# A change to a kernel

A Trainium2 kernel in Tile. Each change is traced through the code before it is run; then its result is given, and at the end why.

## The inputs

From the reference program:

~~~python
D_MODEL = 2048
BATCH = 1
SEQ = 256
DEPTH = 1
CTX_LEN = 256
GRID_W = 64
ATTN_HEADS = 8
ATTN_HEAD_DIM = 64
ATTN_VALUE_DIM = 2 * ATTN_HEAD_DIM
ATTN_WIDTH = ATTN_HEADS * ATTN_VALUE_DIM
QK_WIDTH = 2 * ATTN_HEADS * ATTN_HEAD_DIM
ROPE_THETA = 10000.0
Q_BLOCK = 128
POOL_WINDOWS = (2, 4, 8, 16)
POOL_GROUPS = len(POOL_WINDOWS)
POOL_WIDTH = D_MODEL // 2
POOL_GROUP_DIM = POOL_WIDTH // POOL_GROUPS
N_BRANCHES = 2
D_FF = 4 * D_MODEL
EPS = 1e-6
Q_OFF = 0
K_OFF = Q_OFF + QK_WIDTH
V_OFF = K_OFF + QK_WIDTH
P_OFF = V_OFF + ATTN_WIDTH
G_OFF = P_OFF + POOL_WIDTH
IN_WIDTH = G_OFF + N_BRANCHES * D_MODEL
kernel_name = "hybrid_diffattn_pool_dit_layer"
_drawn_inputs = setup_inputs
def setup_inputs(seed: int = 0) -> dict:
    key = jax.random.key(seed)
    ks = jax.random.split(key, 24)
    f32 = jnp.float32
    def nrm(k, shape, scale):
        return jax.random.normal(k, shape, f32) * scale
    return {
        "x": nrm(ks[0], (BATCH, SEQ, D_MODEL), 1.0),
        "c": nrm(ks[1], (BATCH, D_MODEL), 1.0),
        "ctx": nrm(ks[2], (BATCH, CTX_LEN, D_MODEL), 1.0),
        "c_ctx": nrm(ks[3], (D_MODEL,), 1.0),
        "w_mod": nrm(ks[4], (DEPTH, D_MODEL, 6 * D_MODEL), D_MODEL ** -0.5),
        "b_mod": nrm(ks[5], (DEPTH, 6 * D_MODEL), 0.02),
        "norm_attn_w": 1.0 + nrm(ks[6], (DEPTH, D_MODEL), 0.1),
        "w_in": nrm(ks[7], (DEPTH, D_MODEL, IN_WIDTH), D_MODEL ** -0.5),
        "q_norm_w": 1.0 + nrm(ks[8], (DEPTH, ATTN_HEAD_DIM), 0.1),
        "k_norm_w": 1.0 + nrm(ks[9], (DEPTH, ATTN_HEAD_DIM), 0.1),
        "lambda_q1": nrm(ks[10], (DEPTH, ATTN_HEAD_DIM), 0.1),
        "lambda_k1": nrm(ks[11], (DEPTH, ATTN_HEAD_DIM), 0.1),
        "lambda_q2": nrm(ks[12], (DEPTH, ATTN_HEAD_DIM), 0.1),
        "lambda_k2": nrm(ks[13], (DEPTH, ATTN_HEAD_DIM), 0.1),
        "subln_w": 1.0 + nrm(ks[14], (DEPTH, ATTN_VALUE_DIM), 0.1),
        "pool_w": nrm(ks[15], (DEPTH, POOL_GROUPS, POOL_GROUP_DIM, POOL_GROUP_DIM), POOL_GROUP_DIM ** -0.5),
        "pool_scale": 1.0 + nrm(ks[16], (DEPTH, POOL_WIDTH), 0.1),
        "w_a_up": nrm(ks[17], (DEPTH, ATTN_WIDTH, D_MODEL), ATTN_WIDTH ** -0.5),
        "w_b_up": nrm(ks[18], (DEPTH, POOL_WIDTH, D_MODEL), POOL_WIDTH ** -0.5),
        "w_o": nrm(ks[19], (DEPTH, D_MODEL, D_MODEL), D_MODEL ** -0.5),
        "norm_mlp_w": 1.0 + nrm(ks[20], (DEPTH, D_MODEL), 0.1),
        "w_ff1": nrm(ks[21], (DEPTH, D_MODEL, D_FF), D_MODEL ** -0.5),
        "w_ff2": nrm(ks[22], (DEPTH, D_FF, D_MODEL), D_FF ** -0.5),
    }
def setup_inputs(seed=0):
    import zlib
    import numpy as np
    out = dict(_drawn_inputs(seed))
    spreads = {}
    factors = {'q_norm_w': 4.508,
     'k_norm_w': 3.719,
     'lambda_q1': 200.0,
     'lambda_q2': 158.096,
     'lambda_k2': 8.0}
    for name, (base, spread) in spreads.items():
        noise = np.random.default_rng([zlib.crc32(name.encode()), seed]).standard_normal(out[name].shape)
        drawn = base * np.exp(spread * noise) if base else spread * noise
        out[name] = __import__('jax').numpy.asarray(drawn.astype(out[name].dtype))
    for name, factor in factors.items():
        out[name] = (out[name] * factor).astype(out[name].dtype)
    return out
~~~

## The kernel

This version passes the check below. Lines that stand in the diff are not repeated here, as marked.

~~~python
# ... lines 1 to 5 stand in the diff
from concourse import mybir
from concourse._compat import with_exitstack
F32 = mybir.dt.float32
F32R = mybir.dt.float32r
AF = mybir.ActivationFunctionType
ALU = mybir.AluOpType
AX = mybir.AxisListType
P = 128
D = 2048
KT = D // P
T = 256
NH = 8
EPS = 1e-6
LAM0 = 0.8 - 0.6 * math.exp(0.0)
SQ_MAX = 3.39e38
SUM_MAX = 3.385e38
WINDOWS = (2, 4, 8, 16)
PRM = {}
_o = 0
for _n, _w in (("ident", 128), ("c", 16), ("cc", 16), ("bsa", 16), ("bca", 16), ("nw", 16),
               ("pscale", 8), ("subln", 1), ("edge", 60)):
    PRM[_n] = (_o, _o + _w)
    _o += _w
PRM_W = _o
PRQ = {}
_o = 0
for _n, _w in (("cos", 128), ("sin", 128), ("wq", 64), ("wk", 64), ("lq1", 64), ("lk1", 64),
               ("lq2", 64), ("lk2", 64)):
    PRQ[_n] = (_o, _o + _w)
    _o += _w
PRQ_W = _o
@with_exitstack
def layer(ctx: ExitStack, tc, a, out):
    nc = tc.nc
    pool = ctx.enter_context(tc.tile_pool(name="sb", bufs=1))
    psum = ctx.enter_context(tc.tile_pool(name="ps", bufs=8, space=bass.MemoryType.PSUM))
    act, vec, pe, gp = nc.scalar, nc.vector, nc.tensor, nc.gpsimd
    def bank(name):
        return psum.tile([P, 512], F32, tag="ps", name=name)
    def work(name, shape=None, dt=F32):
        return pool.tile(shape or [P, 512], dt, tag="w2", name=name, bufs=7)
    def s16(name, shape, dt=F32):
        return pool.tile(shape, dt, tag="s16", name=name, bufs=7)
    def s8(name, shape, dt=F32):
        return pool.tile(shape, dt, tag="s8", name=name, bufs=2)
    def small(name, n):
        return pool.tile([P, n], F32, tag="sm", name=name, bufs=12)
    def pairtile(name):
# ... lines 54 to 74 stand in the diff
        vec.tensor_sub(lo, src, hi.bitcast(F32))
    def mm3(o, l_hi, l_lo, r_hi, r_lo, start, stop):
# ... lines 77 to 85 stand in the diff
        vec.scalar_tensor_tensor(t, y, -0.5, y, ALU.mult, ALU.mult)
        vec.tensor_mul(t, t, v)
        vec.scalar_tensor_tensor(y, t, 1.5, y, ALU.add, ALU.mult)
        return y
    prm = pool.tile([P, PRM_W], F32, tag="prm", name="prm")
    prq = s8("prq", [P, PRQ_W])
# ... lines 92 to 100 stand in the diff
        return prm[:, lo:hi]
    def pq(name):
        lo, hi = PRQ[name]
        return prq[:, lo:hi]
    ident = pr("ident")
    ones = pool.tile([P, P], F32, tag="ones", name="ones")
    vec.memset(ones, 1.0)
    ebias = pool.tile([P, 1], F32, tag="ebias", name="ebias")
# ... lines 109 to 115 stand in the diff
    vec.memset(cv.bitcast(F32), 0.0)
    silk = sil.rearrange("p a k -> p k a")
    act.copy(cv[:, :, 0:2], silk)
    vec.tensor_sub(cv[:, :, 2:4], silk, cv[:, :, 0:2].bitcast(F32))
    b1 = small("b1", 16)
    vec.tensor_scalar(b1, pr("bca"), 1.0, None, ALU.add)
    tabs = pool.tile([P, 4, 2, 64], F32, tag="tabs", name="tabs")
    wkt = pool.tile([P, 64], F32, tag="wkt", name="wkt")
    vec.tensor_copy(wkt, pq("wk"))
    for i, w in enumerate(("wq", "wk")):
        wv = pq(w)
        for t in range(2):
            vec.tensor_mul(tabs[:, 2 * i, t, :], pq("cos")[:, t * 64:t * 64 + 64], wv)
            so = tabs[:, 2 * i + 1, t, :].rearrange("p (a b f) -> p a b f", a=2, b=2)
            si = pq("sin")[:, t * 64:t * 64 + 64].rearrange("p (a b f) -> p a b f", a=2, b=2)
            wr = wv.rearrange("p (a b f) -> p a b f", a=2, b=2)
            for b in range(2):
                vec.tensor_mul(so[:, :, b, :], si[:, :, b, :], wr[:, :, 1 - b, :])
    lm = work("lm", [P, 2, 64])
    lam2 = small("lam2", 2)
    for i in range(2):
        vec.tensor_mul(lm[:, i, :], pq(f"lq{i + 1}"), pq(f"lk{i + 1}"))
    vec.reduce_sum(lam2, lm, axis=AX.X)
    act.activation(lam2, lam2, AF.Exp)
    nlam = pool.tile([P, 1], F32, tag="nlam", name="nlam")
    vec.tensor_sub(nlam, lam2[:, 1:2], lam2[:, 0:1])
# ... lines 142 to 180 stand in the diff
        ms = small("ms", 16)
        act.copy(ms, pt[:, 0:16])
        m3 = ms.rearrange("p (i c) -> p i c", c=4)
        col = small("col", 8)
        c3 = col.rearrange("p (i c) -> p i c", c=2)
        vec.tensor_add(c3, m3[:, :, 0:2], m3[:, :, 2:4])
        ks = slice(2 * j, 2 * j + 2)
        vec.tensor_add(c3[:, 0:2, :], c3[:, 0:2, :], b1[:, ks].unsqueeze(2).broadcast_to([P, 2, 2]))
# ... lines 189 to 194 stand in the diff
                                  ALU.mult, ALU.add)
            k8 = (2 * j) % 8
            ht = h[j // 4]
            split(ht[:, 0, k8:k8 + 2, :], ht[:, 1, k8:k8 + 2, :], hw)
    def tokens(nt):
        return [(hL, 0), (hL, 1), (hC, 0), (hC, 1)][:nt]
# ... lines 201 to 216 stand in the diff
        act.activation(sq, ps, AF.Square)
        ss = small("qss", 8)
        vec.reduce_sum(ss, sq.rearrange("p (h d) -> p h d", d=64), axis=AX.X)
        vec.tensor_scalar(ss, ss, 1.0 / 64, EPS, ALU.mult, ALU.add)
        r = rsq(ss, 8)
        r3 = raw.rearrange("p (h d) -> p h d", d=64)
        vec.tensor_mul(r3, r3, r.unsqueeze(2).broadcast_to([P, 8, 64]))
        m1 = work("qm1")
        m3 = m1.rearrange("p (h d) -> p h d", d=64)
        if tt < 2:
            vec.tensor_mul(m3, r3, tabs[:, tab, tt, :].unsqueeze(1).broadcast_to([P, 8, 64]))
            m2 = work("qm2")
            for ax in range(2):
                for b in range(2):
                    o = ax * 32 + b * 16
                    i = ax * 32 + (1 - b) * 16
                    vec.tensor_mul(m2.rearrange("p (h d) -> p h d", d=64)[:, :, o:o + 16], r3[:, :, i:i + 16],
                                   tabs[:, tab + 1, tt, o:o + 16].unsqueeze(1).broadcast_to([P, 8, 16]))
# ... lines 235 to 259 stand in the diff
        for name in ("ga", "cm", "sm", "gm"):
            if name == "ga":
                dst, off = ga_bc, 0
            elif name == "gm":
                mods["gm"] = s8("gm_bc", [P, D])
                dst, off = mods["gm"], 0
            else:
                if "sb" not in mods:
                    mods["sb"] = s16("sb", [P, 2, D])
                dst, off = (mods["sb"][:, 0, :], 0) if name == "cm" else (mods["sb"][:, 1, :], 0)
            for half in range(2):
                acc = pool.tile([P, 1024], F32, tag="macc", name="macc", bufs=2)
                gp.memset(acc, 0.0)
                nc.gpsimd.dma_start(acc[0:1, :], a["b_" + name][half])
                for k in range(KT):
                    raw = raw_chunk(a["w_" + name][half, k])
                    vec.scalar_tensor_tensor(acc, raw, sil[:, 0, k:k + 1], acc, ALU.mult, ALU.add)
                    yield
                for q in range(2):
                    ps = bank("late")
                    pe.matmul(ps, ones, acc[:, q * 512:q * 512 + 512], start=True, stop=True)
                    o = dst[:, half * 1024 + q * 512:half * 1024 + q * 512 + 512]
                    if name == "cm":
                        wr = work("nmw")
                        nc.gpsimd.dma_start(wr, a["nmw"][2 * half + q])
                        vec.scalar_tensor_tensor(o, ps, 1.0, wr, ALU.add, ALU.mult)
                    else:
                        act.copy(o, ps)
    late[0] = late_gen()
# ... lines 289 to 308 stand in the diff
        pp, mx, sm = [], small("mx", 2), small("sm2", 2)
        bs = []
        for p in range(2):
            ps = bank("sc")
            sl = slice(64 * p, 64 * p + 64)
            pe.matmul(ps, qT[sl, h, qt * P:qt * P + P], kT[sl, h, :], start=True, stop=True)
            vec.reduce_max(mx[:, p:p + 1], ps, axis=AX.X)
            bs.append(ps)
        vec.tensor_scalar(mx, mx, -0.125, None, ALU.mult)
        for p in range(2):
            e = work("e")
            act.activation(e, bs[p], AF.Exp, bias=mx[:, p:p + 1], scale=0.125, accum_out=sm[:, p:p + 1])
            pp.append(e)
        r = small("rs", 2)
        vec.reciprocal(r, sm)
        vec.tensor_mul(r[:, 1:2], r[:, 1:2], nlam)
        vec.tensor_scalar(pp[1], pp[1], r[:, 1:2], None, ALU.mult)
        vec.scalar_tensor_tensor(pp[0], pp[0], r[:, 0:1], pp[1], ALU.mult, ALU.add)
        return pp[0]
    def a_transpose(h, qt, at):
        if qt == 0:
            aTs[h] = pool.tile([P, 4, T], F32, tag="aT", name="aT", bufs=2)
        pt = bank("aTp")
        for i in range(4):
            pe.transpose(pt[:, i * P:i * P + P], at[:, i * P:i * P + P], ident)
        act.copy(aTs[h][:, :, qt * P:qt * P + P], pt.rearrange("p (i t) -> p i t", t=P))
    def av(h):
        if h % 2 == 0:
            ob[h // 2] = bank("ob")
        ps = ob[h // 2]
        for kc in range(4):
            pe.matmul(ps[:, (h % 2) * T:(h % 2) * T + T], v[:, kc, h * P:h * P + P], aTs[h][:, kc, :],
                      start=(kc == 0), stop=(kc == 3))
        if h % 2 == 1:
            osb = work("osb")
            act.copy(osb, ps)
# ... lines 345 to 360 stand in the diff
        for u in units + [None]:
            cur = scores(*u) if u else None
            if prev is not None:
                (h, qt), at = prev
                a_transpose(h, qt, at)
# ... lines 366 to 390 stand in the diff
            s0 = 8 - w // 2
            n1 = w // 2 - 1
            e0 = PRM["edge"][0] + sum(x - 1 for x in WINDOWS[:g]) * 2
            for i in range(2):
                src, oth = work("za", [P, T + 16]), work("zb", [P, T + 16])
                gp.memset(src[:, 0:8], 0.0)
                gp.memset(src[:, T + 8:T + 16], 0.0)
                gp.tensor_copy(src[:, 8:T + 8], u[:, i, :])
                step, n = 1, T + 16
                while step < w:
                    n -= step
                    gp.tensor_add(oth[:, 0:n], src[:, 0:n], src[:, step:step + n])
                    src, oth = oth, src
                    step *= 2
                vec.tensor_mul(src[:, s0:s0 + w // 2], src[:, s0:s0 + w // 2], prm[:, e0:e0 + w // 2])
                if n1:
                    vec.tensor_mul(src[:, s0 + T - n1:s0 + T], src[:, s0 + T - n1:s0 + T],
                                   prm[:, e0 + w // 2:e0 + w // 2 + n1])
                vec.scalar_tensor_tensor(d[:, i * T:i * T + T], src[:, s0:s0 + T], 1.0 / w, u[:, i, :],
                                         ALU.mult, ALU.subtract)
# ... lines 411 to 505 stand in the diff
            vec.scalar_tensor_tensor(yt[:, t, fs], yt[:, t, fs], r2[:, t:t + 1], mods["sb"][:, 1, fs], ALU.mult, ALU.add)
            for kk in range(2):
                pe.transpose(pt[:, kk * T + t * P:kk * T + t * P + P],
                             yt[:, t, kp * T + kk * P:kp * T + kk * P + P], ident)
        k8 = (2 * kp) % 8
        ht = h2[kp // 4]
        split(ht[:, 0, k8:k8 + 2, :], ht[:, 1, k8:k8 + 2, :], pt.rearrange("p (a t) -> p a t", t=T))
    acc = s16("acc", [P, 2, D])
    acts = {}
# ... lines 515 to 521 stand in the diff
                mm3(o, hi[:, sl], lo[:, sl], act_slice(h2, k, 0), act_slice(h2, k, 1),
                    k == 0 and f % 2 == 0, k == KT - 1 and f % 2 == 1)
        at = pairtile("act")
        acts[b] = at
        for i in range(4):
            r = work("relu")
            act.activation(r, bs[i], AF.Relu)
            sq = work("rsq2")
            gp.tensor_mul(sq, r, r)
            split(at[:, 0, 2 * i:2 * i + 2, :], at[:, 1, 2 * i:2 * i + 2, :], sq.rearrange("p (a t) -> p a t", t=T))
    def ff2(b):
# ... lines 533 to 539 stand in the diff
                if b == 0:
                    act.copy(acc[:, t, gs], bs[t])
                elif b < 7:
                    vec.tensor_add(acc[:, t, gs], bs[t], acc[:, t, gs])
                else:
                    o = work("o")
                    vec.tensor_mul(o, bs[t], mods["gm"][:, gs])
                    vec.tensor_add(o, o, acc[:, t, gs])
                    nc.sync.dma_start(out[t * P:t * P + P, gs], o)
    ff1(0)
    for b in range(8):
        if b < 7:
            ff1(b + 1)
        else:
            for g in range(4):
                gs = slice(g * 512, g * 512 + 512)
                for t in range(2):
                    gp.tensor_mul(acc[:, t, gs], acc[:, t, gs], mods["gm"][:, gs])
                    gp.tensor_add(acc[:, t, gs], acc[:, t, gs], x1[:, t, gs])
        ff2(b)
def _xs(w):
    k, n = w.shape
    return w.reshape(k // 256, 2, P, n // 512, 512).transpose(3, 0, 2, 1, 4).reshape(n // 512, k // 256, P, 1024)
def _ws(w):
    k, n = w.shape
    return w.reshape(k // 1024, 8, P, n // P, P).transpose(3, 0, 2, 1, 4).reshape(n // P, k // 1024, P, 1024)
def _ko(w):
    k, n = w.shape
    return w.reshape(k // P, P, n // 1024, 1024).transpose(2, 0, 1, 3)
def _cols(v):
    return v.reshape(-1, P).T
def _layout(inp):
    f = {k: np.asarray(v) for k, v in inp.items()}
    m = {}
    def put(name, arr):
# ... lines 575 to 581 stand in the diff
        put("w_" + n, wm[:, chunk[n]].reshape(4, 4, P, 8, 256).transpose(3, 0, 2, 1, 4).reshape(8, 4, P, 1024))
    for n in ("ga", "cm", "sm", "gm"):
        put("w_" + n, _ko(wm[:, chunk[n]]))
        put("b_" + n, bm[chunk[n]].reshape(2, 1, 1024))
    put("nmw", np.broadcast_to(f["norm_mlp_w"][0].reshape(4, 1, 512), (4, P, 512)))
    wi = f["w_in"][0]
    put("w_q", _xs(wi[:, 0:1024]))
    put("w_k", _xs(wi[:, 1024:2048]))
    put("w_v", _xs(wi[:, 2048:3072]))
# ... lines 591 to 597 stand in the diff
    put("w_ff1", _ko(f["w_ff1"][0]))
    w2 = f["w_ff2"][0].reshape(8, 1024, D)
    put("w_ff2", np.stack([_xs(w2[b]) for b in range(8)]))
    edge = []
    t = np.arange(T)
    for w in WINDOWS:
        cnt = np.clip(t + w // 2, 0, T) - np.clip(t - w // 2, 0, T)
        e = np.float32(w) / cnt.astype(np.float32)
        ee = np.concatenate([e[:w // 2], e[T - (w // 2 - 1):] if w > 2 else e[:0]])
        edge.append(np.concatenate([ee, np.zeros(2 * (w - 1) - len(ee), np.float32)]))
    edge = np.concatenate(edge)
    pc = {"ident": np.eye(P, dtype=np.float32), "c": _cols(f["c"][0]), "cc": _cols(f["c_ctx"]),
          "bsa": _cols(bm[chunk["sa"]]), "bca": _cols(bm[chunk["ca"]]), "nw": _cols(f["norm_attn_w"][0]),
          "pscale": _cols(f["pool_scale"][0]), "subln": f["subln_w"][0][:, None],
          "edge": np.broadcast_to(edge, (P, len(edge)))}
    prm = np.zeros((P, PRM_W), np.float32)
    for n, v in pc.items():
        lo = PRM[n][0]
        prm[:, lo:lo + v.shape[1]] = v
    m["prm"] = prm
    inv = (np.float32(10000.0) ** (-np.arange(0, 32, 2, dtype=np.float32) / np.float32(32))).astype(np.float32)
    row = (t // 64).astype(np.float32)[:, None] * inv[None]
    col = (t % 64).astype(np.float32)[:, None] * inv[None]
    cos = np.concatenate([np.cos(row), np.cos(row), np.cos(col), np.cos(col)], 1)
    sin = np.concatenate([-np.sin(row), np.sin(row), -np.sin(col), np.sin(col)], 1)
    pc = {"cos": cos.reshape(2, P, 64).transpose(1, 0, 2).reshape(P, 128),
          "sin": sin.reshape(2, P, 64).transpose(1, 0, 2).reshape(P, 128),
          "wq": f["q_norm_w"], "wk": f["k_norm_w"], "lq1": f["lambda_q1"], "lk1": f["lambda_k1"],
          "lq2": f["lambda_q2"], "lk2": f["lambda_k2"]}
    prq = np.zeros((P, PRQ_W), np.float32)
    for n, v in pc.items():
        lo, hi = PRQ[n]
        prq[:, lo:hi] = np.broadcast_to(v, (P, hi - lo))
    m["prq"] = prq
    return m
def kernel(**inputs):
    import concourse.bacc as bacc
    from concourse.bass_utils import run_bass_kernel_spmd
    arrays = _layout(inputs)
    nc = bacc.Bacc("TRN2", target_bir_lowering=False, num_devices=1)
    aps = {n: nc.dram_tensor(f"in_{n}_dram", v.shape, mybir.dt.from_np(v.dtype), kind="ExternalInput").ap()
           for n, v in arrays.items()}
    out = nc.dram_tensor("out_0_dram", (T, D), F32, kind="ExternalOutput").ap()
    with tile.TileContext(nc) as tc:
        layer(tc, aps, out)
    r = run_bass_kernel_spmd(nc, [{f"in_{n}_dram": v for n, v in arrays.items()}], core_ids=[0])
    return r.results[0]["out_0_dram"].reshape(1, T, D)
~~~

## The check

Each version is built for the chip and then run in the instruction-level simulator with its race detector on. The run must end, and the outputs must be finite and agree with the reference within bounds. A version can fail by a data race, a semaphore race, a deadlock, NaN or inf, wrong values, a read of memory that it has not written, or a refusal by the build. The simulator fills memory that was never written with NaN and refuses most reads of bytes that still belong to an earlier tile. Tile gives a tile its slot at its first write; tiles of one tag take their slots in the order in which the code first writes them, while other ready work may be reordered; a deadlock over slots is found when the kernel is built.

## Change 1, to the kernel above

~~~diff
--- before.py
+++ after.py
@@ -1,5 +1,5 @@
 import math
-from contextlib import ExitStack
+from contextlib import ExitStack, nullcontext
 import numpy as np
 import concourse.bass as bass
 import concourse.tile as tile
@@ -54,21 +54,109 @@
         return s16(name, [P, 2, 8, T], F32R)
     late = [None]
     credit = [0.0]
-    def raw_chunk(src):
-        raw = pool.tile([P, 1024], F32, tag="raw", name="raw", bufs=5)
+    waiting = []
+    def later(n, fn):
+        waiting.append([n, fn])
+    def tick():
+        for w in waiting:
+            w[0] -= 1
+        while waiting:
+            due = [w for w in waiting if w[0] <= 0]
+            if not due:
+                break
+            waiting.remove(due[0])
+            due[0][1]()
+    def flush():
+        while waiting:
+            waiting.pop(0)[1]()
+    def raw_chunk(src, n=1024):
+        raw = pool.tile([P, n], F32, tag="raw", name="raw", bufs=5)
         nc.sync.dma_start(raw, src)
         return raw
-    def wchunk(src, rate=0.0):
-        raw = raw_chunk(src)
-        hi = pool.tile([P, 1024], F32R, tag="whi", name="whi", bufs=3)
-        lo = pool.tile([P, 1024], F32R, tag="wlo", name="wlo", bufs=3)
+    stream = []
+    def plan(name, *idx, rate=0.0):
+        stream.append(((name,) + idx, rate))
+    for m in range(9):
+        for i in range(8 if m < 8 else 0):
+            plan("w_ca" if i < 4 else "w_sa", m, i % 4)
+            if i == 0 and m > 1:
+                plan("w_q", 0, m - 2)
+            if i == 2 and m > 0:
+                plan("w_k", 0, m - 1)
+        if m == 0:
+            for i in range(4):
+                plan("cT", i)
+    for n, ch in (("w_q", 6), ("w_k", 7), ("w_q", 7)):
+        plan(n, 0, ch)
+    for n, g, rate in (("w_v", 0, 0.5), ("w_q", 1, 0.75), ("w_k", 1, 0.75), ("w_v", 1, 0.25)):
+        for ch in range(8):
+            plan(n, g, ch, rate=rate)
+    for g in range(4):
+        for i in range(4):
+            plan("w_p", 2 * g + i // 2, i % 2, rate=0.25)
+        if g > 0:
+            plan("pool_w", g - 1)
+    for fp in range(8):
+        for n in ("w_ga_in", "w_gb_in"):
+            for i in range(4):
+                plan(n, 2 * fp + i // 2, i % 2, rate=0.6)
+            if fp == 0 and n == "w_ga_in":
+                plan("pool_w", 3)
+        for n in ("w_b", "w_a"):
+            for i in range(2):
+                plan(n, 2 * fp + i, 0, rate=0.6)
+    for g in range(4):
+        for ch in range(8):
+            plan("w_o", g, ch, rate=0.6)
+            if g == 0:
+                plan("x", ch // 4, ch % 4)
+    for b in range(9):
+        for k in range(KT if b < 8 else 0):
+            plan("w_ff1", b, k, rate=0.25)
+        for g in range(4 if b > 0 else 0):
+            for ch in range(4):
+                plan("w_ff2", b - 1, g, ch, rate=0.25)
+    AHEAD = 2
+    x1s = []
+    def x1_tile():
+        if not x1s:
+            x1s.append(s16("x1", [P, 2, D]))
+        return x1s[0]
+    loaded = []
+    done = [0]
+    def load_next():
+        key, rate = stream[len(loaded)]
+        src = a[key[0]]
+        for i in key[1:]:
+            src = src[i]
+        if key[0] in ("cT", "x"):
+            dst = cT[:, 4 * key[1]:4 * key[1] + 4, :] if key[0] == "cT" else x1_tile()[:, key[1], key[2] * 512:key[2] * 512 + 512]
+            nc.sync.dma_start(dst, src)
+            loaded.append((key, None, None))
+            return
+        n = src.shape[-1]
+        raw = raw_chunk(src, n)
+        hi = pool.tile([P, n], F32R, tag="whi", name="whi", bufs=3)
+        lo = pool.tile([P, n], F32R, tag="wlo", name="wlo", bufs=3)
         act.copy(hi, raw)
         vec.tensor_sub(lo, raw, hi.bitcast(F32))
+        loaded.append((key, hi, lo))
         credit[0] += rate
         while credit[0] >= 1.0:
             credit[0] -= 1.0
             if late[0] is not None:
                 next(late[0], None)
+    def wchunk(*key):
+        while len(loaded) < min(done[0] + 1 + AHEAD, len(stream)) or loaded[done[0]][1] is None:
+            if loaded and done[0] < len(loaded) and loaded[done[0]][1] is None:
+                done[0] += 1
+                continue
+            load_next()
+        got, hi, lo = loaded[done[0]]
+        assert got == key, (got, key)
+        loaded[done[0]] = None
+        done[0] += 1
+        tick()
         return hi, lo
     def split(hi, lo, src):
         act.copy(hi, src)
@@ -77,9 +165,9 @@
         pe.matmul(o, l_hi, r_hi, start=start, stop=False)
         pe.matmul(o, l_hi, r_lo, start=False, stop=False)
         pe.matmul(o, l_lo, r_hi, start=False, stop=stop)
-    def rsq(v, n):
+    def rsq(v, n, tag=None):
         mk = (lambda nm: small(nm, n)) if n <= 16 else (lambda nm: work(nm, [P, n]))
-        y = mk("rq_y")
+        y = pool.tile([P, n], F32, tag=tag, name=tag, bufs=2) if tag else mk("rq_y")
         act.activation(y, v, AF.Ln, scale=2.0 ** -64)
         act.activation(y, y, AF.Exp, scale=-0.5, bias=ebias)
         t = mk("rq_t")
@@ -92,9 +180,8 @@
     nc.sync.dma_start(prm, a["prm"])
     xT = s16("xT", [P, KT, T])
     cT = s16("cT", [P, KT, T])
-    for dst, src in ((xT, a["xT"]), (cT, a["cT"])):
-        for i in range(4):
-            nc.sync.dma_start(dst[:, 4 * i:4 * i + 4, :], src[i])
+    for i in range(4):
+        nc.sync.dma_start(xT[:, 4 * i:4 * i + 4, :], a["xT"][i])
     nc.scalar.dma_start(prq, a["prq"])
     def pr(name):
         lo, hi = PRM[name]
@@ -109,7 +196,7 @@
     vec.memset(ebias, -32.0 * math.log(2.0))
     sg = small("sg", 32)
     act.activation(sg, prm[:, PRM["c"][0]:PRM["cc"][1]], AF.Sigmoid)
-    ls = nc.scalar.preload_act_table_set("natural_log_exp_and_others")
+    tc.keep_in_program_order(act.preload_act_table_set("natural_log_exp_and_others"))
     sil = pool.tile([P, 2, KT], F32, tag="sil", name="sil")
     vec.tensor_mul(sil.rearrange("p a k -> p (a k)"), sg, prm[:, PRM["c"][0]:PRM["cc"][1]])
     cv = s8("cv", [P, KT, P], F32R)
@@ -142,39 +229,25 @@
     vec.tensor_scalar(nlam, nlam, -LAM0, None, ALU.add)
     sub8 = pool.tile([P, 1], F32, tag="sub8", name="sub8")
     vec.tensor_scalar(sub8, pr("subln"), 1.0 - LAM0, None, ALU.mult)
-    for src in (xT, cT):
-        sb = bank("ssq")
-        for i in range(8):
-            sq = work("sq")
-            act.activation(sq, src[:, 2 * i:2 * i + 2, :].rearrange("p a t -> p (a t)"), AF.Square)
-            pe.matmul(sb, ones, sq, start=(i == 0), stop=(i == 7))
-        v = work("v", [P, T])
-        act.copy(v, sb[:, 0:T])
-        vec.tensor_add(v, v, sb[:, T:2 * T])
-        vec.tensor_scalar(v, v, 1.0 / D, EPS, ALU.mult, ALU.add)
-        r = rsq(v, T)
-        for i in range(8):
-            vec.tensor_mul(src[:, 2 * i:2 * i + 2, :], src[:, 2 * i:2 * i + 2, :],
-                           r.unsqueeze(1).broadcast_to([P, 2, T]))
     hL = [pairtile(f"hL{i}") for i in range(2)]
     hC = [pairtile(f"hC{i}") for i in range(2)]
     def act_slice(tiles, k, part):
         return tiles[k // 8][:, part, k % 8, :]
     def tok(tiles, k, part, t):
         return tiles[k // 8][:, part, k % 8, t * P:t * P + P]
-    def mod_step(j):
-        ps = bank("mod")
-        for s, w in enumerate(("w_ca", "w_sa")):
-            for ch in range(4):
-                hi, lo = wchunk(a[w][j, ch])
-                for kk in range(4):
-                    k = 4 * ch + kk
-                    sl = slice(kk * 256, kk * 256 + 256)
-                    o = ps[:, s * 256:s * 256 + 256]
-                    pe.matmul(o, cv[:, k, :], hi[:, sl], start=(k == 0), stop=False)
-                    pe.matmul(o, cv[:, k, :], lo[:, sl], start=False, stop=(k == 15))
+    def mod_chunk(m, i, ps):
+        hi, lo = wchunk("w_ca" if i < 4 else "w_sa", m, i % 4)
+        o = ps[:, i // 4 * 256:i // 4 * 256 + 256]
+        for kk in range(4):
+            k = 4 * (i % 4) + kk
+            sl = slice(kk * 256, kk * 256 + 256)
+            pe.matmul(o, cv[:, k, :], hi[:, sl], start=(k == 0), stop=False)
+            pe.matmul(o, cv[:, k, :], lo[:, sl], start=False, stop=(k == 15))
+    def mod_rows(ps):
         rows = work("rows", [4, 512])
         act.copy(rows, ps[0:4, :])
+        return rows
+    def mod_columns(j, rows, rC):
         pt = bank("modT")
         for i in range(4):
             pe.transpose(pt[:, 4 * i:4 * i + 4], rows[:, i * P:i * P + P], ident[0:4, 0:4])
@@ -189,6 +262,8 @@
         vec.tensor_mul(c3[:, 0:2, :], c3[:, 0:2, :], pr("nw")[:, ks].unsqueeze(2).broadcast_to([P, 2, 2]))
         vec.tensor_add(c3[:, 2:4, :], c3[:, 2:4, :], pr("bsa")[:, ks].unsqueeze(2).broadcast_to([P, 2, 2]))
         for t, (src, h) in enumerate(((xT, hL), (cT, hC))):
+            if t == 1:
+                normalize(cT, rC, j)
             hw = work("hw", [P, 2, T])
             for kk in range(2):
                 vec.tensor_scalar(hw[:, kk, :], src[:, 2 * j + kk, :], c3[:, kk, t:t + 1], c3[:, 2 + kk, t:t + 1],
@@ -201,16 +276,16 @@
     def xmm(banks, toks, k, hi, lo, sl, first, last):
         for ps, (h, t) in zip(banks, toks):
             mm3(ps, tok(h, k, 0, t), tok(h, k, 1, t), hi[:, sl], lo[:, sl], first, last)
-    def xstat(w, banks, toks, nk=8, rate=0.0):
+    def xstat(w, banks, toks, nk=8):
         for ch in range(nk):
-            hi, lo = wchunk(w[ch], rate)
+            hi, lo = wchunk(*w, ch)
             for kk in range(2):
                 k = 2 * ch + kk
                 xmm(banks, toks, k, hi, lo, slice(kk * 512, kk * 512 + 512), k == 0, k == 2 * nk - 1)
-            yield
+            yield len(banks)
     qT = s8("qT", [P, NH, T])
     kT = s16("kT", [P, NH, 2 * T])
-    def qk_evac(ps, tt, g, dest, tab):
+    def qk_evac(ps, tt, g, dest, tab, wait):
         raw = work("qraw")
         act.copy(raw, ps)
         sq = work("qsq")
@@ -235,25 +310,74 @@
             gp.tensor_add(m1, m1, m2)
         else:
             vec.tensor_mul(m3, r3, wkt.unsqueeze(1).broadcast_to([P, 8, 64]))
-        pt = bank("qkT")
-        for i in range(4):
-            pe.transpose(pt[:, i * P:i * P + P], m1[:, i * P:i * P + P], ident)
-        act.copy(dest[:, 4 * g:4 * g + 4, tt * P:tt * P + P], pt.rearrange("p (i t) -> p i t", t=P))
-    kb = [bank(f"k0_{t}") for t in range(4)]
-    qb = [bank(f"q0_{t}") for t in range(2)]
-    mod_step(0)
-    for j in range(8):
-        if j < 7:
-            mod_step(j + 1)
-        for w, bs in ((a["w_k"][0], kb), (a["w_q"][0], qb)):
-            hi, lo = wchunk(w[j])
-            for kk in range(2):
-                k = 2 * j + kk
-                xmm(bs, tokens(len(bs)), k, hi, lo, slice(kk * 512, kk * 512 + 512), k == 0, k == KT - 1)
+        def turn():
+            pt = bank("qkT")
+            for i in range(4):
+                pe.transpose(pt[:, i * P:i * P + P], m1[:, i * P:i * P + P], ident)
+            act.copy(dest[:, 4 * g:4 * g + 4, tt * P:tt * P + P], pt.rearrange("p (i t) -> p i t", t=P))
+        later(wait, turn)
+    def norm_rows(src):
+        sb = bank("ssq")
+        for i in range(8):
+            sq = work("sq")
+            act.activation(sq, src[:, 2 * i:2 * i + 2, :].rearrange("p a t -> p (a t)"), AF.Square)
+            pe.matmul(sb, ones, sq, start=(i == 0), stop=(i == 7))
+        v = work("v", [P, T])
+        act.copy(v, sb[:, 0:T])
+        vec.tensor_add(v, v, sb[:, T:2 * T])
+        vec.tensor_scalar(v, v, 1.0 / D, EPS, ALU.mult, ALU.add)
+        return rsq(v, T, "aT")
+    def normalize(src, r, i):
+        vec.tensor_mul(src[:, 2 * i:2 * i + 2, :], src[:, 2 * i:2 * i + 2, :], r.unsqueeze(1).broadcast_to([P, 2, T]))
+    rL = norm_rows(xT)
+    for i in range(8):
+        normalize(xT, rL, i)
+    ps = bank("mod")
+    for i in range(8):
+        mod_chunk(0, i, ps)
+    rows = mod_rows(ps)
+    while len(loaded) < 12:
+        load_next()
+    rC = norm_rows(cT)
+    def first_group(w, bs, j):
+        hi, lo = wchunk(w, 0, j)
+        for kk in range(2):
+            k = 2 * j + kk
+            for t, at in enumerate(tokens(len(bs))):
+                xmm([bs[t]], [at], k, hi, lo, slice(kk * 512, kk * 512 + 512), k == 0, k == KT - 1)
+                yield
+    def steps(g, n):
+        for _ in range(n):
+            next(g)
+    kb, qb = [], []
+    for m in range(1, 8):
+        ps = bank("mod")
+        for i in range(8):
+            mod_chunk(m, i, ps)
+            if i == 0:
+                if m == 2:
+                    qb = [bank(f"q0_{t}") for t in range(2)]
+                if m > 1:
+                    gq = first_group("w_q", qb, m - 2)
+                    steps(gq, 2)
+                mod_columns(m - 1, rows, rC)
+            elif i == 1:
+                if m > 1:
+                    steps(gq, 2)
+            else:
+                if i == 2:
+                    kb = kb or [bank(f"k0_{t}") for t in range(4)]
+                    gk = first_group("w_k", kb, m - 1)
+                steps(gk, 1 if i < 6 else 2)
+        rows = mod_rows(ps)
+    mod_columns(7, rows, rC)
+    steps(first_group("w_q", qb, 6), 4)
+    steps(first_group("w_k", kb, 7), 8)
+    steps(first_group("w_q", qb, 7), 4)
     for t in range(4):
-        qk_evac(kb[t], t, 0, kT, 2)
+        qk_evac(kb[t], t, 0, kT, 2, 2 + t)
     for t in range(2):
-        qk_evac(qb[t], t, 0, qT, 0)
+        qk_evac(qb[t], t, 0, qT, 0, 6 + t)
     ga_bc = s8("ga_bc", [P, D])
     mods = {}
     def late_gen():
@@ -289,20 +413,22 @@
     v = s16("v", [P, 4, 1024])
     def v_group(g):
         bs = [bank(f"v{g}_{t}") for t in range(4)]
-        yield from xstat(a["w_v"][g], bs, tokens(4), rate=1.0)
+        yield from xstat(("w_v", g), bs, tokens(4))
         for t in range(4):
             act.copy(v[:, t, g * 512:g * 512 + 512], bs[t])
     def k_group(g):
         bs = [bank(f"k{g}_{t}") for t in range(4)]
-        yield from xstat(a["w_k"][g], bs, tokens(4), rate=1.0)
+        yield from xstat(("w_k", g), bs, tokens(4))
         for t in range(4):
-            qk_evac(bs[t], t, g, kT, 2)
+            qk_evac(bs[t], t, g, kT, 2, 2 + t)
     def q_group(g):
         bs = [bank(f"q{g}_{t}") for t in range(2)]
-        yield from xstat(a["w_q"][g], bs, tokens(2), rate=0.5)
+        for _ in xstat(("w_q", g), bs, tokens(2)):
+            yield 0
         for t in range(2):
-            qk_evac(bs[t], t, g, qT, 0)
+            qk_evac(bs[t], t, g, qT, 0, 2 + t)
     oT = pairtile("oT")
+    heads = [0]
     aTs = {}
     ob = {}
     def scores(h, qt):
@@ -345,16 +471,19 @@
             sq = work("osq")
             act.activation(sq, ps, AF.Square)
             vec.tensor_scalar(sq, sq, SQ_MAX, None, ALU.min)
-            sp = bank("osum")
-            pe.matmul(sp, ones, sq, start=True, stop=True)
-            vv = work("ov")
-            vec.tensor_scalar(vv, sp, SUM_MAX, 1.0 / P, ALU.min, ALU.mult)
-            vec.tensor_scalar(vv, vv, EPS, None, ALU.add)
-            r = rsq(vv, 512)
-            vec.scalar_tensor_tensor(r, sp, SUM_MAX, r, ALU.is_lt, ALU.mult)
-            vec.scalar_tensor_tensor(osb, osb, sub8, r, ALU.mult, ALU.mult)
-            o2 = osb.rearrange("p (a t) -> p a t", t=T)
-            split(oT[:, 0, h - 1:h + 1, :], oT[:, 1, h - 1:h + 1, :], o2)
+            def norm():
+                sp = bank("osum")
+                pe.matmul(sp, ones, sq, start=True, stop=True)
+                vv = work("ov")
+                vec.tensor_scalar(vv, sp, SUM_MAX, 1.0 / P, ALU.min, ALU.mult)
+                vec.tensor_scalar(vv, vv, EPS, None, ALU.add)
+                r = rsq(vv, 512)
+                vec.scalar_tensor_tensor(r, sp, SUM_MAX, r, ALU.is_lt, ALU.mult)
+                vec.scalar_tensor_tensor(osb, osb, sub8, r, ALU.mult, ALU.mult)
+                o2 = osb.rearrange("p (a t) -> p a t", t=T)
+                split(oT[:, 0, h - 1:h + 1, :], oT[:, 1, h - 1:h + 1, :], o2)
+                heads[0] += 2
+            later(3, norm)
     def attention(h0, h1):
         units = [(h, qt) for h in range(h0, h1) for qt in range(2)]
         prev = None
@@ -366,25 +495,27 @@
                 if qt == 1 and h > h0:
                     av(h - 1)
             if u is None:
+                yield
                 av(h1 - 1)
             prev = (u, cur)
             yield
     ybh = [None]
+    diff = []
     def pooling():
         yb = pairtile("yb")
         ybh[0] = yb
-        pw = [None, None]
+        diff.clear()
         for g, w in enumerate(WINDOWS):
             ps = bank("pin")
             for i in range(2):
                 for kc in range(2):
-                    hi, lo = wchunk(a["w_p"][2 * g + i, kc], 0.5)
+                    hi, lo = wchunk("w_p", 2 * g + i, kc)
                     for kk in range(8):
                         k = 8 * kc + kk
                         sl = slice(kk * P, kk * P + P)
                         mm3(ps[:, i * T:i * T + T], hi[:, sl], lo[:, sl], act_slice(hL, k, 0), act_slice(hL, k, 1),
                             k == 0, k == KT - 1)
-                    yield
+                    yield 2
             u = work("u", [P, 2, T])
             act.copy(u, ps.rearrange("p (a t) -> p a t", t=T))
             d = work("d")
@@ -411,95 +542,100 @@
             dh = work("dh", [P, 512], F32R)
             dl = work("dl", [P, 512], F32R)
             split(dh, dl, d)
-            if g % 2 == 0:
-                pw[0], pw[1] = wchunk(a["pool_w"][g // 2], 0.5)
-            pd = bank("pd")
-            for i in range(2):
-                for k in range(2):
-                    sl = slice((g % 2) * 512 + k * T + i * P, (g % 2) * 512 + k * T + i * P + P)
-                    mm3(pd[:, i * T:i * T + T], pw[0][:, sl], pw[1][:, sl], dh[:, k * T:k * T + T],
-                        dl[:, k * T:k * T + T], k == 0, k == 1)
-            y = work("py", [P, 2, T])
-            for i in range(2):
-                act.activation(y[:, i, :], pd[:, i * T:i * T + T], AF.Copy, scale=pr("pscale")[:, 2 * g + i:2 * g + i + 1])
-            split(yb[:, 0, 2 * g:2 * g + 2, :], yb[:, 1, 2 * g:2 * g + 2, :], y)
+            if g > 0:
+                pool_out(g - 1, *diff[g - 1])
+            diff.append((dh, dl))
+    def pool_out(g, dh, dl):
+        wh, wl = wchunk("pool_w", g)
+        pd = bank("pd")
+        for i in range(2):
+            for k in range(2):
+                sl = slice(k * T + i * P, k * T + i * P + P)
+                mm3(pd[:, i * T:i * T + T], wh[:, sl], wl[:, sl], dh[:, k * T:k * T + T],
+                    dl[:, k * T:k * T + T], k == 0, k == 1)
+        y = work("py", [P, 2, T])
+        for i in range(2):
+            act.activation(y[:, i, :], pd[:, i * T:i * T + T], AF.Copy, scale=pr("pscale")[:, 2 * g + i:2 * g + i + 1])
+        split(ybh[0][:, 0, 2 * g:2 * g + 2, :], ybh[0][:, 1, 2 * g:2 * g + 2, :], y)
     mix = []
-    def wstat(ps, w, f, nkc, tiles, rate):
+    def wstat(ps, w, f, nkc, tiles):
         for i in range(2):
             for kc in range(nkc):
-                hi, lo = wchunk(w[f + i, kc], rate)
+                hi, lo = wchunk(w, f + i, kc)
                 for kk in range(8):
                     k = 8 * kc + kk
                     sl = slice(kk * P, kk * P + P)
                     mm3(ps[:, i * T:i * T + T], hi[:, sl], lo[:, sl], act_slice(tiles, k, 0), act_slice(tiles, k, 1),
                         k == 0, k == 8 * nkc - 1)
-                yield
+                yield 2
     def gates():
         for fp in range(8):
             if fp % 4 == 0:
                 mix.append(pairtile(f"mix{fp // 4}"))
             part = []
-            for gname, wname in (("w_ga_in", "w_a"), ("w_gb_in", "w_b")):
+            for gname in ("w_ga_in", "w_gb_in"):
                 pg = bank("pg")
-                yield from wstat(pg, a[gname], 2 * fp, 2, hL, 0.5)
+                yield from wstat(pg, gname, 2 * fp, 2, hL)
                 sgm = work("sgm")
                 act.activation(sgm, pg, AF.Sigmoid)
+                part.append(sgm)
+                if fp == 0 and gname == "w_ga_in":
+                    pool_out(3, *diff[3])
+            for i, wname in ((1, "w_b"), (0, "w_a")):
+                if wname == "w_a":
+                    assert heads[0] == NH
                 py = bank("pyy")
-                yield from wstat(py, a[wname], 2 * fp, 1, [oT] if wname == "w_a" else [ybh[0]], 0.5)
-                vec.tensor_mul(sgm, sgm, py)
-                part.append(sgm)
+                yield from wstat(py, wname, 2 * fp, 1, [oT] if wname == "w_a" else [ybh[0]])
+                vec.tensor_mul(part[i], part[i], py)
             vec.tensor_add(part[0], part[0], part[1])
             k8 = (2 * fp) % 8
             m = mix[fp // 4]
             split(m[:, 0, k8:k8 + 2, :], m[:, 1, k8:k8 + 2, :], part[0].rearrange("p (a t) -> p a t", t=T))
-    def run(bulk, side=None, every=1):
-        n = 0
-        for _ in bulk:
-            n += 1
-            if side is not None and n % every == 0:
+    def run(bulk, side, every):
+        n = -every
+        for w in bulk:
+            n += w
+            while n >= every:
+                n -= every
                 next(side, None)
-        if side is not None:
-            for _ in side:
-                pass
     def chain(*gens):
         for g in gens:
             yield from g
-    run(v_group(0))
-    run(chain(k_group(1), q_group(1), v_group(1)), attention(0, 4), 3)
-    run(pooling(), attention(4, 8), 1)
-    run(gates())
-    act_ln = nc.scalar.preload_act_table_set("natural_log_exp_and_others")
-    x1 = s16("x1", [P, 2, D])
-    for t in range(2):
-        nc.gpsimd.dma_start(x1[:, t, :], a["x"][t])
+    run(v_group(0), iter(()), 1)
+    run(chain(q_group(1), k_group(1), v_group(1), pooling(), gates()), attention(0, 8), 5.4)
+    flush()
+    tc.keep_in_program_order(act.preload_act_table_set("natural_log_exp_and_others"))
+    x1 = x1_tile()
     ssq = small("ssq8", 8)
     yt = s16("yt", [P, 2, D])
     for g in range(4):
         bs = [bank(f"wo{t}") for t in range(2)]
         for ch in range(8):
-            hi, lo = wchunk(a["w_o"][g, ch], 0.5)
+            hi, lo = wchunk("w_o", g, ch)
             for kk in range(2):
                 k = 2 * ch + kk
                 xmm(bs, [(mix, 0), (mix, 1)], k, hi, lo, slice(kk * 512, kk * 512 + 512), k == 0, k == KT - 1)
         gs = slice(g * 512, g * 512 + 512)
+        if g == 3:
+            while "gm" not in mods:
+                next(late[0])
+        with (tc.high_priority(2000) if g == 3 else nullcontext()):
+            tmp = [work("xtmp") for t in range(2)]
+            for t in range(2):
+                vec.tensor_mul(tmp[t], bs[t], ga_bc[:, gs])
+            for t in range(2):
+                vec.tensor_add(x1[:, t, gs], tmp[t], x1[:, t, gs])
+                sq = work("x1sq")
+                act.activation(sq, x1[:, t, gs], AF.Square, accum_out=ssq[:, 4 * t + g:4 * t + g + 1])
+            if g == 3:
+                rv = small("rv", 2)
+                vec.reduce_sum(rv, ssq.rearrange("p (t g) -> p t g", g=4), axis=AX.X)
+                vec.tensor_scalar(rv, rv, 1.0 / D, EPS, ALU.mult, ALU.add)
+                r2 = rsq(rv, 2)
         for t in range(2):
-            tmp = work("xtmp")
-            vec.tensor_mul(tmp, bs[t], ga_bc[:, gs])
-            vec.tensor_add(x1[:, t, gs], tmp, x1[:, t, gs])
-            sq = work("x1sq")
-            act.activation(sq, x1[:, t, gs], AF.Square, accum_out=ssq[:, 4 * t + g:4 * t + g + 1])
-    while "gm" not in mods:
-        next(late[0])
-    for g in range(4):
-        gs = slice(g * 512, g * 512 + 512)
-        for t in range(2):
-            gp.tensor_mul(yt[:, t, gs], x1[:, t, gs], mods["sb"][:, 0, gs])
-    rv = small("rv", 2)
-    vec.reduce_sum(rv, ssq.rearrange("p (t g) -> p t g", g=4), axis=AX.X)
-    vec.tensor_scalar(rv, rv, 1.0 / D, EPS, ALU.mult, ALU.add)
-    r2 = rsq(rv, 2)
+            vec.tensor_mul(yt[:, t, gs], x1[:, t, gs], mods["sb"][:, 0, gs])
     h2 = [pairtile(f"h2_{i}") for i in range(2)]
-    for kp in range(8):
+    def hidden2(kp):
         fs = slice(kp * T, kp * T + T)
         pt = bank("h2T")
         for t in range(2):
@@ -515,7 +651,11 @@
     def ff1(b):
         bs = [bank(f"f1_{i}") for i in range(4)]
         for k in range(KT):
-            hi, lo = wchunk(a["w_ff1"][b, k], 0.5)
+            if b == 0 and k % 2 == 0:
+                for kp in ((0, 1) if k == 0 else (k // 2 + 1,)):
+                    if kp < 8:
+                        hidden2(kp)
+            hi, lo = wchunk("w_ff1", b, k)
             for f in range(8):
                 sl = slice(f * P, f * P + P)
                 o = bs[f // 2][:, (f % 2) * T:(f % 2) * T + T]
@@ -533,7 +673,7 @@
         at = [acts[b]]
         for g in range(4):
             bs = [bank(f"f2_{t}") for t in range(2)]
-            for _ in xstat(a["w_ff2"][b, g], bs, [(at, 0), (at, 1)], nk=4, rate=0.5):
+            for _ in xstat(("w_ff2", b, g), bs, [(at, 0), (at, 1)], nk=4):
                 pass
             gs = slice(g * 512, g * 512 + 512)
             for t in range(2):
@@ -575,7 +715,7 @@
         m[name] = np.ascontiguousarray(arr)
     for n, s in (("xT", "x"), ("cT", "ctx")):
         put(n, f[s][0].T.reshape(4, 4, P, T).transpose(0, 2, 1, 3))
-    put("x", f["x"][0].reshape(2, P, D))
+    put("x", f["x"][0].reshape(2, P, 4, 512).transpose(0, 2, 1, 3))
     wm, bm = f["w_mod"][0], f["b_mod"][0]
     chunk = {n: slice(i * D, (i + 1) * D) for i, n in enumerate(("sa", "ca", "ga", "sm", "cm", "gm"))}
     for n in ("ca", "sa"):
@@ -591,7 +731,7 @@
     put("w_p", _ws(wi[:, 3072:4096]))
     put("w_ga_in", _ws(wi[:, 4096:6144]))
     put("w_gb_in", _ws(wi[:, 6144:8192]))
-    put("pool_w", f["pool_w"][0].reshape(2, 2, 2, P, T).transpose(0, 3, 1, 2, 4).reshape(2, P, 1024))
+    put("pool_w", f["pool_w"][0].reshape(4, 2, P, T).transpose(0, 2, 1, 3).reshape(4, P, 512))
     put("w_a", _ws(f["w_a_up"][0]))
     put("w_b", _ws(f["w_b_up"][0]))
     put("w_o", _xs(f["w_o"][0]))
~~~

### Trace

1. Hunks in order.
- Import of `nullcontext`.
- `waiting`/`later`/`tick`/`flush` defer PE work by a count of `wchunk` calls.
- `stream`/`plan`/`load_next`/`wchunk` replace direct loads: tags `raw` (5), `whi` and `wlo` (3 each), look-ahead 2.
- `rsq` may place `y` in tag `aT` (2 slots).
- `cT` is now loaded from the stream; table preloads go through `tc.keep_in_program_order`.
- Normalization is split into `norm_rows`/`normalize`; `mod_step` into `mod_chunk`/`mod_rows`/`mod_columns`; `first_group` interleaves w_q and w_k.
- `qk_evac` defers its transposes; `av` defers its norm; `pool_out` runs one group late; gates take w_b before w_a, with an assert on `heads`.
- `run` is weighted, with 5.4 per attention step.
- The w_o tail computes `yt` on vector per group; `hidden2` moves into `ff1(0)`.
- Layouts of `x` and `pool_w` change.

2. Does the stream match its consumers, given `assert got == key`? For m=0 the plan is eight mod chunks and four `cT`, 12 entries, as in `while len(loaded) < 12`. The next `wchunk` has done=8 and sees `loaded[8][1] is None`; it advances to 12 and then loads. m=1: mod 0, 1, 2, w_k 0, mod 3 to 7; the consumer opens `gk` at i==2. m=2: mod 0, w_q 0; the consumer opens `gq` at i==0. After m=7 the order w_q 6, w_k 7, w_q 7 agrees. Then v0, q1, k1, v1; w_p×4 with pool_w g-1 from g=1; ga×4, pool_w 3, gb×4, w_b×2, w_a×2. All match. Steps add up too: w_k is 1+1+1+1+2+2=8, w_q 2+2=4.

3. Are three `whi` slots enough while `gk` holds w_k from i=2 to i=7? w_k at index s; mod 3, 4 and 5 are s+1, s+2, s+3. The copy for s+3 needs a slot: s+1 is released after its mod matmuls, and if the slots rotated instead, the remaining w_k matmuls depend only on hL/hC columns already emitted by `mod_columns(m-1)` and can go earlier as ready work. No cycle.

4. PSUM in that phase: four k banks, two q banks, one `mod`, one `modT` make 8. `act.copy(rows, ps[0:4, :])` releases a mod bank before the next m. The `start=` at column 256 in a mod bank clears bits of a bank whose first group has stopped already; the Trainium skill's PSUM page says bits are cleared and not data, so the first 256 columns remain.

5. `cT` is squared as a whole in `norm_rows(cT)`, emitted before any `normalize(cT, rC, j)`; each j normalizes rows 2j and 2j+1 before `hw` reads them. `rL` and `rC` occupy both `aT` slots; rC's last reader is `mod_columns(7)`, before attention's first aT write.

6. Tag `w2` (7 slots) at the six evacuations: five m1 held by `later`, plus raw, m1 and m2 of the sixth, is 8. Does m2 wait for ever? A slot comes from the first m1, released by `turn`, at the second w_v chunk. That transpose needs a bank after v0's four, whose weights use only raw/whi/wlo. All k and q banks are released by their `raw` copies, before that m2. These transposes are ready work and do not depend on m2, so the slot arrives. This relies on reordering, which Tile has.

7. Are head 4's qT and kT written before `scores` reads them? Step n fires at weight ≥ 5.4(n+1). Head 4 is n=9, 54. k1 ends at 32; its turns fire on v1's second to fifth `wchunk`, the last at ch4, whose yield makes 52. At ch5 the weight is 56, so the read is emitted after the write. q1 turned during k1. `av(4)` falls at n=13, 75.6, after v1's evacuation at 64.

8. `heads[0] == NH`: pooling ends at 96, and n=18 needs 102.6, reached at ga's fourth yield (104). That emits `av(7)` and `later(3, norm)`. Ticks: pool_w 3, gb 0, gb 1. The norm is emitted before w_b and w_a, so heads is 8, and `pool_out(3)` precedes w_b.

9. `w2` in pooling, worst point: group 2's body at weight 88. Held: pp0, dh1, dl1, osb, sq, then u and za make 7, and zb is the eighth. dh1/dl1 are released by `pool_out(1)`'s pd matmuls, which need pool_w 1 and a bank, no w2 slot; the y tile comes only afterwards. They can be scheduled, so zb and d get slots, leaving pp0, osb, sq, u, za, zb, d. The next norm: sq goes at the osum matmul, and pp0, osb, dh2, dl2, vv, rq_y, rq_t make 7. That closes.

10. PSUM in v1: four v banks, ob, two sc, aTp are 8; qkT or osum waits for sc, drained by exp. After k1, pp0 and four m1 leave two slots for the two e tiles at weight 36; the first turn follows, and later turns free one each. No ring.

11. s16 (7): during gates hL0, hL1, oT, yb, mix0, sb, mix1 are 7, kT and v having finished by step 8. The first x DMA is emitted in the last w_a `wchunk`, after the last reads of hL and yb, so x1 gets a slot. yt and the two h2 tiles bring mix, sb, x1 to 7. acts and acc follow as mix and yt end. s8: ga_bc takes cv's slot, gm takes qT's, both released.

12. x1 data: the plan puts `x` (t, q) after w_o 0 chunk 4t+q. Group 0 reads entries 0 and 4, loaded by chunk 7 with look-ahead. New layout (2,4,P,512) fits the destination [P,512]. `pool_w` (4,P,512) indexed `k * T + i * P` is the same matrix.

13. Late work: about 79 resumes by the end of gates, so ga_bc (32) and cm (64) have been emitted before group 0 reads them; the sm copies precede the gm tile, which `while "gm" not in mods` forces. ff adds 64, so gm completes. `hidden2` gives kp=k//2 by k: 0 and 1 at k=0, then k//2+1.

14. Sigmoid of ga 0 now precedes the last norm's Ln/Exp. The skill's ScalarE page says the compiler back end puts a load before each activation that needs one, so this costs time. `keep_in_program_order` and `high_priority` are not described; nothing printed contradicts their use.

15. Weighing: no fault followed to a failure. The riskiest new access is head 4's read of kT, ordered by ch4's turn at 52 against 54; next is the w2 shortage of steps 6 and 9, closed by transposes and pd matmuls that need no w2 slot. The forecast is a pass, with residual risk of a slot deadlock at build.

Verdict before the run: it passes the check (chance of passing: 77 in 100).

### Result

The version passed the check.

## Why change 1 passed

A near version read memory that it had not written, or went out of bounds:

~~~text
RuntimeError: Attempt to read data for sbuf tensor cT_65 (id: 9) accessed memory that's uninitialized
~~~

From that version to this one:

~~~diff
--- before.py
+++ after.py
@@ -337,4 +337,6 @@
         mod_chunk(0, i, ps)
     rows = mod_rows(ps)
+    while len(loaded) < 12:
+        load_next()
     rC = norm_rows(cT)
     def first_group(w, bs, j):
@@ -419,5 +421,5 @@
         yield from xstat(("w_k", g), bs, tokens(4))
         for t in range(4):
-            qk_evac(bs[t], t, g, kT, 2, 3 + 2 * t)
+            qk_evac(bs[t], t, g, kT, 2, 2 + t)
     def q_group(g):
         bs = [bank(f"q{g}_{t}") for t in range(2)]
@@ -427,4 +429,5 @@
             qk_evac(bs[t], t, g, qT, 0, 2 + t)
     oT = pairtile("oT")
+    heads = [0]
     aTs = {}
     ob = {}
@@ -480,5 +483,6 @@
                 o2 = osb.rearrange("p (a t) -> p a t", t=T)
                 split(oT[:, 0, h - 1:h + 1, :], oT[:, 1, h - 1:h + 1, :], o2)
-            later(4, norm)
+                heads[0] += 2
+            later(3, norm)
     def attention(h0, h1):
         units = [(h, qt) for h in range(h0, h1) for qt in range(2)]
@@ -579,4 +583,6 @@
                     pool_out(3, *diff[3])
             for i, wname in ((1, "w_b"), (0, "w_a")):
+                if wname == "w_a":
+                    assert heads[0] == NH
                 py = bank("pyy")
                 yield from wstat(py, wname, 2 * fp, 1, [oT] if wname == "w_a" else [ybh[0]])
@@ -597,5 +603,5 @@
             yield from g
     run(v_group(0), iter(()), 1)
-    run(chain(q_group(1), k_group(1), v_group(1), pooling(), gates()), attention(0, 8), 6)
+    run(chain(q_group(1), k_group(1), v_group(1), pooling(), gates()), attention(0, 8), 5.4)
     flush()
     tc.keep_in_program_order(act.preload_act_table_set("natural_log_exp_and_others"))
~~~

The easiest place to break was the split of `cT`'s loading from its first read. The change moves the four `cT` loads into `stream`, where they are entries 8 to 11, behind the eight m=0 mod chunks. Only `load_next` issues them, and `wchunk` calls it only as far as it looks ahead.

The last m=0 call, `mod_chunk(0, 7, ps)`, runs with `done[0]` at 7, so it loads until `len(loaded)` is 7 + 1 + 2 = 10. That covers entries 0 to 9, so just the first two `cT` quarters, columns 0 to 7, have been written in program order.

`norm_rows(cT)` squares all 16 columns. Its pairs i = 4 to 7 read columns 8 to 15, which entries 10 and 11 write. `while len(loaded) < 12: load_next()` issues those two before `rC = norm_rows(cT)`.

The near version lacks that loop. Its message names `cT_65` as uninitialized, which fits. It does not name the reader; likely it is the `Square` activation for i = 4.

The deciding rule comes from the code and the message: a load that the program issues after the read cannot supply it, and the simulator refuses most reads of bytes never written, this one of `cT` included. Later, `wchunk` skips the four entries because their second field is `None`.

On a chip. No chip run of this version is shown, and a pass in the simulator leaves that open.

The trace in hindsight. The forecast was right. Step 6 is false in one detail: it says the k and q banks are released by their `raw` copies, but `act.activation(sq, ps, AF.Square)` in `qk_evac` reads the same bank after the copy, so the bank goes free only after that square. The square still comes before the sixth m2, so the step's conclusion stands.

Step 2 came closest to the real risk: it counted "eight mod chunks and four `cT`, 12 entries" and quoted the loop, but used it only to match stream keys. Step 5 took `cT` as complete at `norm_rows`. Neither noted that look-ahead alone reaches 10 entries, leaving two quarters unloaded, so the real risk was passed over and step 15 named `kT` as riskiest instead.

The pass settles the slot doubts of steps 3, 6, 9 and 10 for this build, and the use of `keep_in_program_order` and `high_priority` in step 14, whose builder rules are not printed.

To carry over. When a tile's loads move into a look-ahead queue, count how many entries have been issued at the tile's first whole-tile read, and check that this includes every piece of it.
